# A change to a kernel

A Trainium2 kernel in raw Bass. Each change is traced through the code before it is run; then its result is given, and at the end why.

## The inputs

From the reference program:

~~~python
D_MODEL = 2048
BATCH = 1
SEQ = 256
DEPTH = 1
CONV_CH = 1024
CONV_K = 31
N_HEADS = 8
QK_NOPE = 128
QK_ROPE = 64
V_HEAD = 128
QK_HEAD = QK_NOPE + QK_ROPE
Q_LORA = 768
KV_LORA = 512
ATTN_CH = N_HEADS * V_HEAD
MIX_WIDTH = CONV_CH + ATTN_CH
IN_COLS = 2 * CONV_CH + Q_LORA + KV_LORA + QK_ROPE
ROPE_THETA = 10000.0
Q_BLOCK = 128
D_FF = ((8 * D_MODEL // 3 + 255) // 256) * 256
EPS = 1e-6
POOL_WIDTH = D_MODEL // 2
POOL_WINDOWS = (2, 4, 8, 16)
POOL_GROUP = POOL_WIDTH // len(POOL_WINDOWS)
LRU_WIDTH = D_MODEL // 2
LRU_HEADS = 8
LRU_HEAD_DIM = LRU_WIDTH // LRU_HEADS
CONV_WIDTH = 4
LRU_C = 8.0
MIX_WIDTH_2 = POOL_WIDTH + LRU_WIDTH
IN_PROJ_WIDTH = POOL_WIDTH + 2 * LRU_WIDTH
PEER_HEADS = 8
PEER_N_KEYS = 128
PEER_N_EXPERTS = PEER_N_KEYS * PEER_N_KEYS
PEER_D_KEY = 256
PEER_HALF = PEER_D_KEY // 2
PEER_TOPK = 16
PEER_CHUNK = 128
_drawn_inputs = setup_inputs
def setup_inputs(seed=0):
    out = dict(first_inputs(seed))
    for name, value in second_inputs(seed + 1).items():
        if name != "x":
            out[name + "_2"] = value
    return out
def setup_inputs(seed=0):
    import zlib
    import numpy as np
    out = dict(_drawn_inputs(seed))
    spreads = {}
    factors = {'conv_ln_b': 3.154,
     'norm1_g_2': 3.928,
     'pool_b_2': 7.617,
     'pool_scale_2': 18.987,
     'conv_b_2': 12.506,
     'gate_a_b_2': 64.0,
     'gate_x_b_2': 50.406,
     'norm2_g_2': 30.272,
     'norm_f_g_2': 7.851}
    for name, (base, spread) in spreads.items():
        noise = np.random.default_rng([zlib.crc32(name.encode()), seed]).standard_normal(out[name].shape)
        drawn = base * np.exp(spread * noise) if base else spread * noise
        out[name] = __import__('jax').numpy.asarray(drawn.astype(out[name].dtype))
    for name, factor in factors.items():
        out[name] = (out[name] * factor).astype(out[name].dtype)
    return out
~~~

## The kernel

This version passes the check below. Parts that the changes do not touch are left out, as marked.

~~~python
from contextlib import ExitStack
import numpy as np
import concourse.bass as bass
from concourse import mybir
ALU = mybir.AluOpType
ACT = mybir.ActivationFunctionType
AX = mybir.AxisListType
F32 = mybir.dt.float32
F32R = mybir.dt.float32r
I32 = mybir.dt.int32
U32 = mybir.dt.uint32
P = 128
S = 256
TT = S // P
D = 2048
DT = D // P
# ... lines 17 to 26 left out
EPS = 1e-6
# ... lines 28 to 33 left out
LCONV = 4
PH = 8
NKEY = 128
TOPK = 16
HSLOTS = TT * TOPK
SLOTS = PH * HSLOTS
NEG = -3.0e38
HROWS = PH * TOPK
# ... lines 42 to 47 stand in the diff
    sums = [("v", t, n, k) for t in range(TT) for n in range(PH) for k in range(TOPK)]
    order, taken, first = [], 0, 2 * TOPK
    for j, what in enumerate(products):
        order.append(what)
        if (j + 1 - first) * EARLY >= (taken + 1) * (PRODUCTS - first):
            order.append(sums[taken])
            taken += 1
    return order + sums[taken:]
# ... lines 56 to 66 stand in the diff
ROWS_FREE = {2: 1, 8: 2, 20: 4, 24: 5, 31: 6, 37: 7, 43: PH}
ROWS_ALL = 24
ROWS_FROM = {21: 3, 22: 3}
ROWS_SIGNAL = [*range(18), *ROWS_LEFT[SCATTERED][0:6]]
def row_buffers():
    before, uses, count, plan = {}, {}, {}, []
    ring, base = [], 0
    for j, what in enumerate(ROW_ORDER):
        if j in ROWS_AT:
            turn = (j - base) % len(ring) if ring else 0
            kept = [b for b in [*ring[turn:], *ring[:turn]] if b not in ROWS_LEFT.get(j, ())]
            ring, base = [*ROWS_AT[j], *kept], j
        b = ring[(j - base) % len(ring)]
        signal = ROWS_SIGNAL[b]
        uses[signal] = uses.get(signal, 0) + 1
        user = row_user(*what)
        count[user] = count.get(user, 0) + 1
        plan.append((b, uses[signal], count[user], before.get(b, before.get(ROWS_FROM.get(b)))))
# ... lines 85 to 90 stand in the diff
def group_after(u, first):
    g, rest = divmod(u - first, 3)
    return g if rest == 0 and 0 <= g < GROUPS else None
RING = 4
TILE_HOMES = RING
UNIT = 2048
KU = 8
# ... lines 98 to 100 left out
def unit_plan():
    seq = [("in1", 26, True), ("kraw", 1, False), ("ukv", HEADS // 2, False), ("uq", HEADS, False), ("out1", 16, True)]
    for j, (_, n) in enumerate(CHUNKS):
# ... lines 104 to 108 left out
    for name, n, split in seq:
        unit[name], piece[name], plain[name] = len(free), n_piece, n_plain
        for _ in range(n):
# ... lines 112 to 136 left out
def param_columns():
    at, col = {}, 0
# ... lines 139 to 143 left out
def build(nc, A, out):
    PC, NPARAM = param_columns()
    with ExitStack() as ctx:
        def sem(name):
            return ctx.enter_context(nc.semaphore(name))
        base = -(-nc.sbuf_base // 64) * 64
        place = {}
        at = base
# ... lines 152 to 155 left out
        def sb(name, region, start, shape, dt=F32):
            return nc.alloc_sbuf_tensor_at(name, shape, dt, offset=place[region] + 4 * start)
# ... lines 158 to 168 left out
            t = sb(name, "rest", r_at[0], shape, dt)
# ... lines 170 to 173 left out
        ident = keep("ident", [P, P])
        ones = keep("ones", [P, P])
        choice_at = r_at[0]
# ... lines 177 to 179 left out
        turned_at = r_at[0]
# ... lines 181 to 183 left out
        small = keep("small", [P, 64])
        halfpi = keep("halfpi", [P, 1])
        iota = keep("iota", [P, P])
# ... lines 187 to 189 left out
        dots = keep("dots", [P, SLOTS])
        sq_sum_at = r_at[0]
        sq_sum = keep("sq_sum", [P, 2, S])
        sq_r_at = r_at[0]
# ... lines 194 to 214 left out
        silu = sb("silu", "arena", 2 * HCH * S, [P, 2, S])
        hid = sb("hid", "arena", 2 * HCH * S + 2 * S, [P, 2, S])
        LPAD = LCONV - 1
        p_u = sb("p_u", "arena", 0, [P, 8, WMAX + S])
        l_x = sb("l_x", "arena", 2176, [P, 8, LPAD + S])
        l_i = sb("l_i", "arena", 2176, [P, 8, S])
        l_gelu = sb("l_gelu", "arena", 4248, [P, 8, S])
        l_xc = sb("l_xc", "arena", 6296, [P, 8, S])
        win = sb("win", "arena", 8344, [P, WMAX + S])
        win2 = sb("win2", "arena", 8616, [P, WMAX + S])
        edge = sb("edge", "arena", 8888, [P, len(POOL_WINDOWS), WMAX])
# ... lines 226 to 228 left out
        acc = sb("acc", "arena", 0, [P, TT, D])
        keysT = sb("keysT", "tmp", 0, [P, 2 * PH, NKEY])
        gain_d = sb("gain_d", "arena", TT * D + 2 * PH * NKEY, [P, D])
        W0 = UNIT0["out2"] + 16
        ring = [("raw", (W0 + m) % RING * UNIT) for m in range(4)]
        homes = [("res", 0), ("res", D), ("tmp", D), ("arena", 2 * D), ("arena", 4 * D), ring[0]]
        homes += [("whi", 0), ("whi", D), ("wlo", 0), ("xlo", 0), ("xlo", D), ("wlo", D), ring[1]]
        homes += [ring[2], ring[3], ("mix", 0), ("mix", D), ("tmp", 0)]
        row = [sb(f"row{n}", region, start, [P, D]) for n, (region, start) in enumerate(homes)]
        homes = [("xhi", 0), ("xhi", GATHERED), ("xhi", 2 * GATHERED), ("arena", 2 * D + 2 * GATHERED),
                 ("arena", 2 * D), ("arena", 2 * D + GATHERED)]
        homes = [homes[m] for m in (0, 1, 2, 4, 5, 3)]
# ... lines 241 to 252 stand in the diff
        wq_homes += [("xlo", 0), ("xlo", D), ("wlo", D), *ring[1:]]
        wq = [sb(f"wq{m}", region, start, [P, KU, 2, P]) for m, (region, start) in enumerate(wq_homes)]
        qh = sq_r
        sc = [sb(f"sc{t}", "xhi", t * 2 * PH * NKEY, [P, PH, 2, NKEY]) for t in range(TT)]
        work = sb("work", "spare", 0, [P, 2, NKEY])
        cand = sb("cand", "spare", 256, [P, TOPK * TOPK])
        cand2 = sb("cand2", "spare", 512, [P, TOPK * TOPK])
        top_v = sb("top_v", "spare", 768, [P, 2, TOPK])
        top_i = sb("top_i", "spare", 800, [P, 2, TOPK], U32)
        top_f = sb("top_f", "spare", 832, [P, 2, TOPK])
        ctop = sb("ctop", "spare", 864, [P, TOPK])
        cpos = sb("cpos", "spare", 880, [P, TOPK], U32)
        cposi = sb("cposi", "spare", 896, [P, 2, TOPK], I32)
        cposf = sb("cposf", "spare", 928, [P, 2, TOPK])
        pl_all = ctx.enter_context(nc.psum_tensor("pl", [P, 2048], F32))
        pg_all = ctx.enter_context(nc.psum_tensor("pg", [P, 2048], F32))
        pl = [pl_all[:, n * 512:(n + 1) * 512] for n in range(4)]
        pg = [pg_all[:, n * 512:(n + 1) * 512] for n in range(4)]
        def parts(pair):
            v = pl_all[:, pair * 1024:(pair + 1) * 1024].rearrange("p (f h s) -> p f h s", f=2, h=2)
# ... lines 273 to 364 left out
        wq_in += [s for s in [sem(f"wq_in{n}") for n in range(1, PH)] for _ in range(2)]
# ... lines 366 to 374 left out
        gain_in = sem("gain_in")
# ... lines 376 to 380 left out
        row_added = sem("row_added")
        row_summed = sem("row_summed")
# ... lines 383 to 385 left out
        hot_used = sem("hot_used")
        spread_ready = sem("spread_ready")
        tile_full = slot_full
        tile_used = sem("tile_used")
        dense_done = sem("dense_done")
        sums_ready = sem("sums_ready")
        diag_ready = sem("diag_ready")
        y_ready = sem("y_ready")
# ... lines 394 to 397 left out
        fin_sq = sem("fin_sq")
# ... lines 399 to 430 left out
        def _(sp):
            for c in range(4):
                sp.dma_start(res[:, 4 * c:4 * c + 4, :], A["x"][:, 4 * c:4 * c + 4, :]).then_inc(x_in[c], 16)
            sp.dma_start(par[:], A["par"]).then_inc(par_in, 16)
            def slot_free(unit, i=None, step=0):
                if unit < RING:
                    return
                split, count = FREE[unit - RING]
                s = w_lo if split else plain_used
                if i is None:
                    sp.wait_ge(s, count)
                else:
                    sp.wait_ge(s, i * step + (count - step))
            def split_unit(unit, src, k=KU):
                dst = raw[:, unit % RING, 0:k * CG].rearrange("p (k c) -> p k c", k=k)
                sp.dma_start(dst, src).then_inc(slot_full[unit % RING], 16)
# ... lines 447 to 465 left out
            for u in range(UNIT0["kraw"] + 1):
                slot_free(u)
                sp.dma_start(raw[:, u % RING, :], A["w_in"][u]).then_inc(slot_full[u % RING], 16)
                if u == 3:
                    sp.dma_start(angle[:].bitcast(I32), A["positions"].broadcast_to([P, S])).then_inc(pos_in, 16)
            for n in range(HEADS // 2):
# ... lines 472 to 474 left out
                sp.dma_start(plain(u, KVT, c), block_of(A["w_ukv"], 0, KVT, n * c, c)).then_inc(slot_full[u % RING], 16)
            for m in range(HEADS):
# ... lines 477 to 479 left out
                for a in range(2):
                    for at, c, m in ((a * NOPE, 0, NOPE), (2 * NOPE + a * ROPE, NOPE, ROPE)):
                        src = block_of(A["w_uq"], half * QLT // 2, QLT // 2, (2 * n + a) * QK + c, m)
                        sp.dma_start(w[:, :, at:at + m], src).then_inc(slot_full[u % RING], 16)
# ... lines 484 to 487 left out
            for m in range(4):
                u = UNIT0["in2a"] + m
                slot_free(u)
                split_unit(u, block_of(A["w_in_2"], m // 2 * KU, KU, IN2_COLS[m % 2]))
            for n in range(2, 8):
                group(UNIT0["in2a"] + 2 * n, A["w_in_2"], IN2_COLS[n])
            for n, w in enumerate(("gate_a_w_2", "gate_x_w_2")):
                u = UNIT0["gates"] + n
                slot_free(u)
                sp.dma_start(plain(u, 8, P), A[w][0].rearrange("h p c -> p h c")).then_inc(slot_full[u % RING], 16)
            for n in range(8, 12):
                if n == 11:
                    u = UNIT0["pool"]
                    slot_free(u)
                    sp.dma_start(plain(u, 4, 2, 2 * P), A["pool_w_2"][0].rearrange("g (k p) c -> p g k c", p=P))\
                        .then_inc(slot_full[u % RING], 16)
                group(in2_unit(n), A["w_in_2"], IN2_COLS[n])
            groups(UNIT0["out2"], 4, [(A["w_out_2"], j * CG, 2 * CG, 0, KU) for j in range(2)])
            sp.wait_ge(lru_y, 8)
            sp.dma_start(gain_d[:], A["norm2_g_2"].broadcast_to([P, D])).then_inc(zgain_in, 16)
            sp.wait_ge(pool_done, 4)
            sp.dma_start(keysT[:], A["peer_keys_2"]).then_inc(keys_in, 16)
            for m in range(15):
                if 3 <= m < 7:
                    slot_free(W0 + m - 3)
                elif m == 7:
                    sp.wait_ge(piece_used, PIECE0["out2"] + 32)
                elif m >= 13:
                    sp.wait_ge(wq_used, 3)
# ... lines 517 to 529 stand in the diff
                    sp.dma_start(out[0, t * P:(t + 1) * P, q * 512:(q + 1) * 512], acc[:, t, q * 512:(q + 1) * 512])\
                        .then_inc(stored, 16)
            sp.wait_ge(stored, 4 * 16 * TT)
        @block.gpsimd
        def _(pool):
            steps = [0]
            def link(ins):
                steps[0] += 1
                ins.then_inc(const_step, 1)
                pool.wait_ge(const_step, steps[0])
            nc.gpsimd.memset(ones[:], 1.0).then_inc(const_ready, 1)
            link(nc.gpsimd.memset(ident[:], 0.0))
            nc.gpsimd.affine_select(out=ident[:], in_=ident[:], compare_op=ALU.not_equal, fill=1.0, base=0,
# ... lines 543 to 560 left out
            nc.gpsimd.memset(halfpi[:], float(np.pi / 2)).then_inc(const_ready, 1)
# ... lines 562 to 584 left out
            for j, (table, t, n, k) in enumerate(ROW_ORDER):
                b, _, _, before = ROW_PLAN[j]
                if j == 0:
                    pool.wait_ge(sel_first, 1)
                elif (table == "u" and k == 0) or j == 8:
                    pool.wait_ge(sel_ready, t * PH + n + 1)
# ... lines 591 to 594 left out
                if before:
                    user, count = before
                    pool.wait_ge(used_by[user], count)
                at = t * HROWS + n * TOPK + k
# ... lines 599 to 602 left out
        def _(pe):
            mm = nc.tensor.matmul
# ... lines 605 to 614 left out
            def wide_total(name):
# ... lines 616 to 623 left out
                mm(pnorm, ones[:], last[:, 1, :], start=False, stop=True).then_inc(norm_sum, 1)
# ... lines 625 to 655 left out
            def group(piece, banks, rest=None, **k):
                half_group(piece, 0, banks, **k)
                if rest:
                    pe.wait_ge(*rest)
                half_group(piece + 2, 1, banks, **k)
            PAIRS = (pl[0:2], pl[2:4])
            def two_groups(piece, arriving, name, apart=True):
                for x in range(KU):
                    if x % 2 == 0:
                        pe.wait_ge(x_lo, SPLITS[arriving] + x // 2 + 1)
                    for q in range(4):
# ... lines 667 to 670 left out
                        if apart:
                            last = mm(pl[q], w, x_split[:, x].rearrange("p h s -> p (h s)"), start=(x == 0), stop=False,
                                      skip_group_check=True)
# ... lines 674 to 679 left out
                for q in range(4):
                    n = piece + q
                    pe.wait_ge(w_lo, n + 1)
                    for x in range(KU):
                        last = mm(pl[q][:, 0:S], wlo[:, n % 4, x, :], x_split[:, x, 0, :], start=False, stop=False,
                                  skip_group_check=True)
# ... lines 686 to 707 left out
            mm(pg[0][:, 0:1], freq_row[0:1, :], ones[0:1, 0:1], start=True, stop=True).then_inc(freq_done, 1)
# ... lines 709 to 733 left out
            def head_queries(n, half):
# ... lines 735 to 742 left out
                for a in (2, 0, 1):
                    for t in range(QLT // 2):
                        k = half * QLT // 2 + t
                        bank = pg[0][:, 0:S] if a == 2 else pl[n % 2][:, a * S:(a + 1) * S]
                        last = mm(bank, w[:, t, a * NOPE:(a + 1) * NOPE], q_lat[:, k, :], start=(k == 0 and a != 1), stop=(k == QLT - 1),
                                  skip_group_check=True)
# ... lines 749 to 751 left out
            def rotate(n):
                pe.wait_ge(q_ready, 2 * (n + 1 if n < 2 else n) + 1)
                pe.wait_ge(rot_read, n + 1)
                mm(pg[0][:, S:2 * S], rotT[:], q_pe[:, n, :], start=(n != 2), stop=True, skip_group_check=True).then_inc(rot_done, 1)
# ... lines 756 to 759 left out
            mm(pg[2][:, S:2 * S], rotT[:], k_raw[:], start=True, stop=True).then_inc(rot_done, 1)
# ... lines 761 to 796 left out
            def values(hd):
# ... lines 798 to 801 left out
                mm(pg[1 + hd % 2][:, P:S], v_tok[:, 1, v], probT[:, b + S:b + S + P], start=False, stop=True,
                   skip_group_check=True).then_inc(o_done, 1)
# ... lines 804 to 903 left out
            def queries(n, halves=(0, 1), tokens=range(TT), done=wq_used):
                bank, cols, width = pl[n % 2], tokens[0] * P, len(tokens) * P
# ... lines 906 to 931 left out
            def token_rows(t):
                pe.wait_ge(norm_inv, NI["n2"] + 1)
                for m in range(4 * t, 4 * t + 4):
# ... lines 935 to 941 left out
                    bank = pg[f4] if t == 0 else pl[3 - m % 2]
                    for f in range(4):
                        last = nc.tensor.transpose(bank[:, f * P:(f + 1) * P],
                                                   res[:, f4 * 4 + f, t * P:(t + 1) * P], ident[:])
# ... lines 946 to 951 left out
            for t in range(TT):
                last = nc.tensor.transpose(pl[3][:, t * P:(t + 1) * P], rstd[:, t * P:(t + 1) * P], ident[:])
# ... lines 954 to 961 left out
            for n in range(2, PH):
                queries(n)
                if n > 2:
                    peer_scores(n - 1)
            peer_scores(PH - 1)
            def add_row(t, n, k):
                b, use, at, _ = ROW_PLAN[ROW_AT["v", t, n, k]]
                pe.wait_ge(diag_ready, at)
# ... lines 970 to 976 stand in the diff
                if t:
                    pe.wait_ge(spread_ready, GROUPS)
                for m, src in enumerate((choice[:, t, 0, :], choice[:, t, 1, :], dots[:, t * HROWS:(t + 1) * HROWS])):
                    last = nc.tensor.transpose(pl[0][:, m * P:(m + 1) * P], src, ident[:])
                last.then_inc(turned_done, 1)
            def spread_group(t, g):
                n = t * GROUPS + g
# ... lines 984 to 992 stand in the diff
                for t in range(TT):
                    for c, width in ((0, 512), (512, DENSE - 512)):
                        last = mm(pg_all[:, t * 1024 + c:t * 1024 + c + width], spread[t][:, m, :],
# ... lines 996 to 1011 stand in the diff
                if u == TURNED:
                    turn(0)
                g = group_after(u, TURNED + 8)
                if g is not None:
                    spread_group(0, g)
# ... lines 1017 to 1031 stand in the diff
            def copy(o, i):
                return nc.scalar.activation(o, i, ACT.Copy)
            def four(bank):
                return bank[:].rearrange("p (a b) -> p a b", a=4)
            def two(bank):
                return bank[:].rearrange("p (a b) -> p a b", a=2)
            def norm_squares(n, src, sq):
                tiles = NORMS[n][1]
                for t in range(0, tiles, 4):
                    e = min(t + 4, tiles)
                    activation(sq[:, t:e, :], src[:, t:e, :], ACT.Square).then_inc(norm_sq, 1)
            def norm_root(n):
# ... lines 1044 to 1046 left out
                activation(rstd[:], invms[:], ACT.Sqrt).then_inc(norm_rstd, 1)
            def weights_hi(unit, piece, k=KU, i=None, step=0, halves=(0, 1), after=None, parts=(0, 1)):
                for half in halves:
# ... lines 1050 to 1052 left out
                    for f in parts:
# ... lines 1054 to 1058 left out
                        copy(whi[:, n % 4, 0:k, :], w[:, :, f, :]).then_inc(w_hi, 1)
            def input_hi(ready, gain, unit, piece, after):
                def square(t):
                    activation(tmp[:, t:t + 2, :], res[:, t:t + 2, :], ACT.Square).then_inc(norm_sq, 1)
# ... lines 1063 to 1074 left out
            for c in range(4):
                act.wait_ge(x_in[c], 16)
                activation(tmp[:, 4 * c:4 * c + 4, :], res[:, 4 * c:4 * c + 4, :], ACT.Square).then_inc(norm_sq, 1)
# ... lines 1078 to 1082 left out
            for t in range(0, DT, 2):
                act.wait_ge(norm_out, t + 2)
                copy(xhi[:, t:t + 2, :], mix[:, t:t + 2, :]).then_inc(x_hi, 1)
# ... lines 1086 to 1105 left out
            for g in range(1, len(IN1_COLS)):
                weights_hi(UNIT0["in1"] + 2 * g, PIECE0["in1"] + 4 * g)
                in1_out(g - 1)
                if g == 2:
                    act.wait_ge(freq_done, 1)
                    copy(small[:, 32:33], pg[0][:, 0:1]).then_inc(freq_read, 1)
# ... lines 1112 to 1114 left out
                if g == 11:
# ... lines 1116 to 1118 left out
                    activation(cosT[:], cosT[:], ACT.Sin, bias=halfpi[:], scale=-1.0).then_inc(trig_ready, 1)
# ... lines 1120 to 1124 left out
            copy(k_raw[:], pl[2][:, 0:S]).then_inc(in1_ready, 1)
            norm_root(NI["q"])
            for n in range(HEADS // 2):
                act.wait_ge(plain_used, PLAIN0["ukv"] + n + 1)
                copy(k_nope[:, 2 * n:2 * n + 2, :], two(pl[n])).then_inc(kv_ready, 1)
                if n % 2:
                    for a in range(2):
                        copy(v_tok[:, a, n // 2 * 512:(n // 2 + 1) * 512], pg[a][:]).then_inc(kv_ready, 1)
            def queries_out(n):
                act.wait_ge(qpe_done, n + 1)
                copy(q_pe[:, n, :], pg[0][:, 0:S]).then_inc(q_ready, 1)
                act.wait_ge(plain_used, PLAIN0["uq"] + 2 * n + 2)
                copy(q_nope[:, 2 * n:2 * n + 2, :], two(pl[n % 2])).then_inc(q_ready, 1)
# ... lines 1138 to 1144 left out
            def exponentials(hd):
# ... lines 1146 to 1150 left out
                activation(prob[:, b:b + P], score[:, b:b + P], ACT.Exp, bias=small[:, m:m + 1],
                           accum_out=small[:, m + 2:m + 3]).then_inc(exp_ready, 1)
                activation(prob[:, b + P:b + 3 * P], score[:, b + P:b + 3 * P], ACT.Exp, bias=small[:, m + 1:m + 2],
                           accum_out=small[:, m + 3:m + 4]).then_inc(exp_ready, 1)
            def prob_out(hd):
# ... lines 1156 to 1158 left out
                copy(probT[:, hd % 2 * 512:hd % 2 * 512 + 3 * P], pg[1 + hd % 2][:, 0:3 * P]).then_inc(pT_ready, 1)
            def outputs(hd):
                act.wait_ge(o_done, hd + 1)
                copy(mix[:, 8 + hd, :], pg[1 + hd % 2][:, 0:S]).then_inc(o_ready, 1)
# ... lines 1163 to 1165 left out
            def out1_hi(t):
                copy(xhi[:, t:t + 2, :], mix[:, t:t + 2, :]).then_inc(x_hi, 1)
# ... lines 1168 to 1188 left out
            activation(sq_ln[:, 0:4, :], mix[:, 8:12, :], ACT.Square).then_inc(norm_sq, 1)
# ... lines 1190 to 1208 left out
            activation(sq_ln[:, 4:8, :], mix[:, 12:16, :], ACT.Square).then_inc(norm_sq, 1)
# ... lines 1210 to 1215 left out
            def gains(a, name, norm, g, i=None):
# ... lines 1217 to 1227 left out
            def layer(name, turns, copied, ready, src, sq, next_weights):
                u, n = UNIT0[name], PIECE0[name]
                def out(g, i=None):
                    done = n + 6 if g == 0 and i is None else n + 4 * (g + 1)
                    act.wait_ge(piece_used, done if i is None else i * 8 + done)
                    copy(two_tiles(src, g, i), parts(g % 2)[0]).then_inc(copied, 1)
                    act.wait_ge(ready, 3 + g if i is None else i * 2 + (3 + g))
                    activation(two_tiles(sq, g, i), two_tiles(src, g, i), ACT.Square).then_inc(norm_sq, 1)
# ... lines 1236 to 1249 left out
            for c, (t0, n) in enumerate(CHUNKS):
                u, pc = UNIT0[f"gu{c}"], PIECE0[f"gu{c}"]
                def gate_out(i=None):
# ... lines 1253 to 1255 left out
                    copy(silu[:], parts(0)[0]).then_inc(gate_copied, 1)
                    act.wait_ge(gate_scaled, pairs + 2 if i is None else i + (pairs + 2))
                    activation(silu[:], silu[:], ACT.Silu).then_inc(silu_ready, 1)
                def hidden_hi(at, i=None):
                    act.wait_ge(mul_ready, pairs + at + 2 if i is None else i + (pairs + at + 2))
                    d = hhi[:, 2 * at:2 * at + 2, :] if i is None else hhi[:, bass.ds(i * 2 + 2 * at, 2), :]
                    copy(d, hid[:]).then_inc(hid_hi, 1)
# ... lines 1263 to 1275 left out
                def down_squares(g, i=None):
# ... lines 1277 to 1279 left out
                    activation(two_tiles(mix, g, i), two_tiles(tmp, g, i), ACT.Square).then_inc(norm_sq, 1)
# ... lines 1281 to 1295 left out
            activation(small[:, 0:8], small[:, 0:8], ACT.Exp, scale=-1.0).then_inc(lam_exp, 1)
# ... lines 1297 to 1316 left out
            for hd in range(8):
                activation(l_m[:, hd, :], l_r[:, hd, :], ACT.Tanh, scale=small[:, 16 + hd:17 + hd]).then_inc(decay, 1)
            act.wait_ge(decay, 8)
            for hd in range(8):
                activation(l_r[:, hd, :], l_r[:, hd, :], ACT.Exp, scale=small[:, 8 + hd:9 + hd]).then_inc(decay, 1)
            in2_hi(10)
            gelu(9)
            for hd in range(8):
                act.wait_ge(mult_arg, hd + 1)
                activation(l_m[:, hd, :], l_m[:, hd, :], ACT.Sqrt).then_inc(mult_ready, 1)
# ... lines 1327 to 1330 left out
            for t in range(0, DT, 4):
                act.wait_ge(*((pool_y, t + 4) if t < 8 else (lru_y, t - 4)))
                copy(xhi[:, t:t + 4, :], mix[:, t:t + 4, :]).then_inc(x_hi, 1)
# ... lines 1334 to 1336 left out
            def query_squares(g, i=None):
# ... lines 1338 to 1341 left out
                activation(sq_r[:, g % 2], two_tiles(res, g, i), ACT.Square).then_inc(norm_sq, 1)
# ... lines 1343 to 1355 left out
            def late_query_weights(m):
                nc.scalar.dma_start(wq[m][:].rearrange("p k f c -> p (k f c)"), A["peer_wq_2"][m]).then_inc(wq_in[m], 16)
            def query_copy(n, tokens=range(TT), done=wq_used, ready=wq_ready):
# ... lines 1359 to 1362 left out
                copy(qh[:, n % 2, :, c], pl[n % 2].rearrange("p (f s) -> p f s", f=2)[:, :, c]).then_inc(ready, 1)
            def score_copy(n, tokens=range(TT)):
                act.wait_ge(sc_done, 1 if n == 0 and tokens[0] == 0 else n + 2)
                bank = four(pl[2 + n % 2])
                for t in tokens:
                    copy(sc[t][:, n], bank[:, 2 * t:2 * t + 2]).then_inc(sc_ready, 1)
            def gate_exp(t, n):
                act.wait_ge(sel_max, t * PH + n + 1)
                at = t * HROWS + n * TOPK
                g = gate[:, at:at + TOPK]
                activation(g, g, ACT.Exp, scale=small[:, 56 + t:57 + t]).then_inc(sel_exp, 1)
# ... lines 1374 to 1377 left out
            def weight_matrix(t, n, k):
                at = ROW_PLAN[ROW_AT["v", t, n, k]][2]
                if k <= 1:
                    act.wait_ge(weight_ready, t * PH // 2 + n // 2 + 1)
                if at > 4:
                    act.wait_ge(row_added, at - 4)
                c = t * HROWS + n * TOPK + k
                activation(diag[:, (at - 1) % 4, :], ident[:], ACT.Copy, scale=dots[:, c:c + 1]).then_inc(diag_ready, 1)
            def final_root(t):
                act.wait_ge(fin_inv, t + 1)
                activation(small[:, 36 + t:37 + t], small[:, 34 + t:35 + t], ACT.Sqrt).then_inc(fin_rstd, 1)
# ... lines 1389 to 1391 left out
            copy(small[:, 56:56 + TT], pl[3][:, 0:TT * P].rearrange("p (t c) -> p t c", t=TT)[:, :, 0]).then_inc(rstd_tok, 1)
            for m in range(8):
                act.wait_ge(tok_T, m + 1)
                t, f4 = m // 4, m % 4
                copy(acc[:, t, f4 * 512:(f4 + 1) * 512], pg[f4] if t == 0 else pl[3 - m % 2]).then_inc(tok_r, 1)
# ... lines 1397 to 1401 left out
            for n in range(3, PH):
# ... lines 1403 to 1411 left out
            score_copy(PH - 1)
            def turned_copy(t):
                act.wait_ge(turned_done, t + 1)
                copy(turned[:], pl[0][:, 0:3 * P].rearrange("p (m c) -> p m c", m=3)).then_inc(turned_ready, 1)
            def spread_copy(t, g):
                act.wait_ge(hot_used, t * GROUPS + g + 1)
                bank = pg[0] if t and g % 2 else pl[0]
# ... lines 1419 to 1425 stand in the diff
                i = u // TOPK
                if k == 0 and i % 2 == 0 and i >= 4:
                    gelu_dots(i // 2 - 1)
                if k == 9 and 2 <= i + 1 < 2 * PH:
                    gate_exp(*divmod(i + 1, PH))
                if u == TURNED:
                    turned_copy(0)
                g = group_after(u, TURNED + 8)
                if g is not None:
# ... lines 1435 to 1459 stand in the diff
            steps = [0]
            def link(ins):
                steps[0] += 1
                ins.then_inc(dve_step, 1)
                dve.wait_ge(dve_step, steps[0])
            def norm_inverse(n, d):
                dve.wait_ge(norm_sum, n + 1)
                link(V.tensor_scalar(meansq[:], pnorm, 1.0 / d, EPS, ALU.mult, ALU.add))
# ... lines 1468 to 1478 left out
            def weights_lo(unit, piece, k=KU, i=None, step=0, between=None, halves=(0, 1), early=False, parts=(0, 1)):
                for half in halves:
# ... lines 1481 to 1592 left out
            def head_scores(hd):
# ... lines 1594 to 1605 left out
                V.tensor_scalar(small[:, m:m + 2], small[:, 48:50], -1.0, None, ALU.mult).then_inc(s_max, 1)
# ... lines 1607 to 1703 left out
            for c, (t0, n) in enumerate(CHUNKS):
# ... lines 1705 to 1711 left out
                def multiply(at, i=None):
# ... lines 1713 to 1715 left out
                    dve.wait_ge(piece_used, pc + 8 * at + 8 if i is None else i * 8 + (pc + 8 * at + 8))
# ... lines 1717 to 1771 left out
            V.scalar_tensor_tensor(small[:, 0:8], lam, -1.0, lam, ALU.mult, ALU.max).then_inc(lam_abs, 1)
# ... lines 1773 to 1819 left out
            def pool_group(g):
                w = POOL_WINDOWS[g]
                dve.wait_ge(in2_ready, 2 + 4 + g + 1)
                for f in (2 * g, 2 * g + 1):
                    cur, other, spare, step = p_u[:, f, :], win[:], win2[:], 1
                    while step < w:
                        link(V.tensor_tensor(other[:, step:], cur[:, step:], cur[:, 0:WMAX + S - step], ALU.add))
                        cur, other, spare, step = other, spare, other, 2 * step
# ... lines 1828 to 1874 left out
            def out2_out(g, i=None):
# ... lines 1876 to 1883 left out
                gains = par[:, t:t + 2] if i is None else par[:, bass.ds(i * 4 + t, 2)]
# ... lines 1885 to 1918 left out
            def choose(t, n):
# ... lines 1920 to 1923 left out
                at = t * HROWS + n * TOPK
                V.tensor_tensor(gate[:, at:at + TOPK], ctop[:], ctop[:, 0:1].broadcast_to([P, TOPK]), ALU.subtract)\
                    .then_inc(sel_max, 1)
                link(V.tensor_copy(cposf[:], cposi[:]))
                full = [P, TOPK, TOPK]
                j16 = iota16.unsqueeze(1).broadcast_to(full)
                picks = [c_[:].rearrange("p (k j) -> p k j", k=TOPK) for c_ in (cand, cand2)]
                for half in range(2):
                    last = V.tensor_tensor(picks[half], wide(cposf[:, half, :], 2, full), j16, ALU.is_equal)
                link(last)
                for half in range(2):
                    last = V.tensor_tensor(picks[half], picks[half], wide(top_f[:, half, :], 1, full), ALU.mult)
                link(last)
                for half in range(2):
                    last = V.tensor_reduce(choice[:, t, half, n * TOPK:(n + 1) * TOPK], picks[half], AX.X, ALU.add)
                link(last)
                first, second = (choice[:, t, half, n * TOPK:(n + 1) * TOPK] for half in range(2))
                V.scalar_tensor_tensor(expert[:, at:at + TOPK], first, float(NKEY), second, ALU.mult, ALU.add).then_inc(sel_ready, 1)
                dve.wait_ge(sel_ready, t * PH + n + 1)
            def product(t, n, k):
                b, use, _, _ = ROW_PLAN[ROW_AT["u", t, n, k]]
                at = t * HROWS + n * TOPK + k
# ... lines 1946 to 1976 stand in the diff
                dve.wait_ge(dense_done, 1)
                a = acc[:, t, 0:DENSE]
                V.tensor_tensor(a, a, pg_all[:, t * 1024:t * 1024 + DENSE], ALU.add).then_inc(y_ready, 1)
            def row_weights(pair):
                first = pair * 2 * TOPK
                s2 = small[:, 8 * (pair % 2):8 * (pair % 2) + 2]
                g3 = gate[:, first:first + 2 * TOPK].rearrange("p (s k) -> p s k", k=TOPK)
                dve.wait_ge(sel_exp, 2 * pair + 2)
                link(V.tensor_reduce(s2, g3, AX.X, ALU.add))
                link(V.reciprocal(s2, s2))
                link(V.tensor_tensor(g3, g3, wide(s2, 2, [P, 2, TOPK]), ALU.mult))
                dve.wait_ge(act_ready, pair + 1)
# ... lines 1989 to 1995 stand in the diff
                dve.wait_ge(fin_rstd, t + 1)
                for q in range(4):
                    c = slice(q * 512, (q + 1) * 512)
                    V.scalar_tensor_tensor(acc[:, t, c], acc[:, t, c], small[:, 36 + t:37 + t], pl_all[:, c], ALU.mult, ALU.mult)\
                        .then_inc(fin_out, 1)
            def experts(n_first, n_last, halves, done):
                m = slice(n_first, n_last)
# ... lines 2003 to 2006 left out
                full = [P, n_last - n_first, TOPK]
                for half in range(2):
                    last = V.tensor_tensor(halves[half], wide(cposf[:, half, m], 2, full),
                                           iota16.unsqueeze(1).broadcast_to(full), ALU.is_equal)
                link(last)
                for half in range(2):
                    last = V.tensor_tensor(halves[half], halves[half], wide(top_f[:, half, :], 1, full), ALU.mult)
                link(last)
                for half in range(2):
                    last = V.tensor_reduce(choice[:, 0, half, m], halves[half], AX.X, ALU.add)
                link(last)
                V.scalar_tensor_tensor(expert[:, m], choice[:, 0, 0, m], float(NKEY), choice[:, 0, 1, m], ALU.mult, ALU.add)\
# ... lines 2019 to 2026 left out
            V.tensor_tensor(gate[:, 0:TOPK], ctop[:], ctop[:, 0:1].broadcast_to([P, TOPK]), ALU.subtract).then_inc(sel_max, 1)
# ... lines 2028 to 2032 left out
            V.scalar_tensor_tensor(z_tok[:], z_tok[:], small[:, 56:57], gain_d[:], ALU.mult, ALU.mult).then_inc(z_ready, 1)
            dve.wait_ge(z_ready, 1)
            for i in range(2 * PH):
                t, n = divmod(i, PH)
                if i == PH:
                    dve.wait_ge(tok_r, 8)
                    dve.wait_ge(dot_done, HROWS)
                    V.scalar_tensor_tensor(z_tok[:], acc[:, 1, :], small[:, 57:58], gain_d[:], ALU.mult, ALU.mult)\
                        .then_inc(z_ready, 1)
                    dve.wait_ge(z_ready, 2)
                for k in range(TOPK):
# ... lines 2044 to 2046 left out
                    if k == (3 if i else 8) and i + 1 < 2 * PH:
                        best_keys(*divmod(i + 1, PH))
                    if k == (6 if i else 10) and i + 1 < 2 * PH:
                        choose(*divmod(i + 1, PH))
                    g = group_after(i * TOPK + k, TURNED + 4)
                    if g is not None:
                        hot_group(0, g)
            row_weights(PH - 1)
# ... lines 2055 to 2072 stand in the diff
        'gate_a_w_2', 'gate_x_w_2', 'w_out_2', 'norm2_g_2', 'peer_wq_2', 'peer_keys_2', 'peer_u_2', 'peer_v_dense',
        'peer_v_rows', 'norm_f_g_2']
def laid_out(inputs):
    a = {name: np.asarray(v) for name, v in inputs.items()}
    def block(w, k0, k, c, width):
        return w[k0 * P:(k0 + k) * P, c:c + width].reshape(k, P, width).transpose(1, 0, 2)
    a["x"] = a["x"][0].T.reshape(DT, P, S).transpose(1, 0, 2)
    a["conv_w_lo"], a["conv_w_hi"] = a["conv_w"][:, 0:16], a["conv_w"][:, 16:CONV_K]
# ... lines 2081 to 2087 left out
    a["peer_wq_2"] = np.stack([block(w, m % 2 * KU, KU, m // 2 * CG, CG).reshape(P, UNIT) for m in range(2 * PH)])
    a["peer_keys_2"] = np.concatenate([a[name][0].transpose(2, 0, 1) for name in ("peer_keys1_2", "peer_keys2_2")], 1)
    v = a["peer_v_2"][0]
    a["peer_v_dense"] = v[:, 0:DENSE].reshape(NKEY, NKEY, DENSE).transpose(1, 0, 2)
    a["peer_v_rows"] = v[:, DENSE:]
# ... lines 2093 to 2107 left out
~~~

## The check

Each version is built for the chip and then run in the instruction-level simulator with its race detector on. The run must end, and the outputs must be finite and agree with the reference within bounds. A version can fail by a data race, a semaphore race, a deadlock, NaN or inf, wrong values, a read of memory that it has not written, or a refusal by the build. The simulator fills memory that was never written with NaN and refuses most reads of bytes that still belong to an earlier tile. The race detector takes semaphore waits and drains, with what follows from them, as order. Queue order serves between TensorE's matmuls and transposes, except in the row-tile case below; on another engine it does not order a compute instruction's write after an earlier compute instruction's read, whatever the distance. It also counts as data races, when nothing orders them, two engines on one PSUM bank and 32-partition quadrant, reads included; two matmuls from different row tiles of one tiling mode into one bank and quadrant; and two Pool instructions in which different Q7 cores both read or both write the same 16 partitions, the cores being counted from each operand's start partition. A wait on an engine's compute instruction covers its earlier compute instructions. Most reads of SBUF or PSUM bytes last written under another tensor's name are refused, padding included.

## Change 1, to the kernel above

~~~diff
--- before.py
+++ after.py
@@ -42,6 +42,7 @@
 DENSE = 768
 GATHERED = D - DENSE
 EARLY = 100
+ADDED_ROWS = 111
 PRODUCTS = TT * HROWS
 def row_order():
     products = [("u", t, n, k) for t in range(TT) for n in range(PH) for k in range(TOPK)]
@@ -56,11 +57,13 @@
 def row_user(table, t, n, k):
     if table == "u":
         return "dot"
-    return "sum" if t else "add"
+    return "add" if t * HROWS + n * TOPK + k < ADDED_ROWS else "sum"
 ROW_ORDER = row_order()
 ROW_AT = {what: j for j, what in enumerate(ROW_ORDER)}
 SCATTERED = ROW_AT["u", 1, 0, 8]
 LATER = PRODUCTS + EARLY
+ADDED_END = PRODUCTS + ADDED_ROWS
+SUMMED_ROWS = PRODUCTS - ADDED_ROWS
 ROWS_AT = {0: range(2), 2: range(2, 4), 8: range(4, 6), 20: range(6, 7), 24: range(7, 9), 31: range(9, 11), 37: range(11, 13),
            43: range(13, 17), SCATTERED: range(17, 18), LATER: range(18, 24)}
 ROWS_LEFT = {SCATTERED: (4, 5, 6, 7, 8, 11, 12, 13, 14), LATER: range(18)}
@@ -85,6 +88,7 @@
         before[b] = (user, count[user])
     return plan
 ROW_PLAN = row_buffers()
+GAIN_AT = 48
 GROUP = 4
 GROUPS = P // GROUP
 TURNED = TOPK * (PH + 1)
@@ -241,12 +245,15 @@
         row += [sb(f"row{len(row) + n}", region, start, [P, GATHERED]) for n, (region, start) in enumerate(homes)]
         choice = sb("choice", "rest", choice_at, [P, TT, 2, HROWS])
         turned = sb("turned", "rest", turned_at, [P, 3, P])
-        hot_a = sb("hot_a", "arena", 4 * D, [P, 2, GROUP, NKEY])
-        hot_b = sb("hot_b", "arena", 4 * D + 2 * GROUP * NKEY, [P, 2, GROUP, NKEY])
+        hot_homes = [("arena", 4 * D), ("arena", 4 * D + 2 * GROUP * NKEY), ("rest", sq_r_at)]
+        hot_a = [sb(f"hot_a{m}", region, start, [P, GROUP, NKEY]) for m, (region, start) in enumerate(hot_homes)]
+        hot_b = [sb(f"hot_b{m}", region, start + GROUP * NKEY, [P, GROUP, NKEY]) for m, (region, start) in enumerate(hot_homes)]
+        HOTS = len(hot_homes)
         spread = [sb(f"spread{t}", region, 0, [P, NKEY, P]) for t, region in enumerate(("raw", "xlo"))]
-        tile_homes = [("rest", sq_r_at), ("spare", 0), ("arena", 4 * D), ("arena", 4 * D + DENSE)]
+        tile_homes = [("spare", 0), ("rest", sq_r_at), ("arena", 4 * D), ("arena", 4 * D + DENSE)]
         v_tile = [sb(f"v_tile{m}", region, start, [P, DENSE]) for m, (region, start) in enumerate(tile_homes)]
-        gain_row = sb("gain_row", "arena", 4 * D, [P, D])
+        gain_homes = [("arena", 4 * D + 2 * DENSE), ("rest", choice_at), ("rest", turned_at), ("rest", sq_sum_at)]
+        gain_row = [sb(f"gain_row{q}", region, start, [P, 512]) for q, (region, start) in enumerate(gain_homes)]
         scrap = sb("scrap", "raw", 0, [P, TT, D])
         diag = sb("diag", "rest", sq_sum_at, [P, 4, P])
         wq_homes = [("tmp", D), ("arena", 2 * D), ("arena", 4 * D), *ring, ("whi", 0), ("whi", D), ("wlo", 0)]
@@ -517,13 +524,16 @@
                 sp.dma_start(wq[m][:].rearrange("p k f c -> p (k f c)"), A["peer_wq_2"][m]).then_inc(wq_in[m], 16)
             sp.wait_ge(sel_ready, TT * PH)
             for m in range(NKEY):
-                if m == 2:
+                if m == 1:
                     sp.wait_ge(hot_used, TT * GROUPS)
                 elif m >= TILE_HOMES:
                     sp.wait_ge(tile_used, m - TILE_HOMES + 1)
+                if m == GAIN_AT:
+                    sp.wait_ge(row_added, ADDED_ROWS)
+                    gains = A["norm_f_g_2"].rearrange("(q a n) -> q a n", q=4, a=1)
+                    for q in range(4):
+                        sp.dma_start(gain_row[q][0:1, :], gains[q]).then_inc(gain_in, 16)
                 sp.dma_start(v_tile[m % TILE_HOMES][:], A["peer_v_dense"][m]).then_inc(tile_full[m % TILE_HOMES], 16)
-            sp.wait_ge(tile_used, NKEY)
-            sp.dma_start(gain_row[0:1, :], A["norm_f_g_2"].rearrange("(a n) -> a n", a=1)).then_inc(gain_in, 16)
             for t in range(TT):
                 for q in range(4):
                     sp.wait_ge(fin_out, 4 * t + q + 1)
@@ -970,7 +980,7 @@
                 pe.wait_ge(row_full[b], 16 * use)
                 for c, width in ((DENSE, 256), (1024, 512), (1536, 512)):
                     last = mm(pl_all[:, c:c + width], diag[:, (at - 1) % 4, :], row[b][:, c - DENSE:c - DENSE + width],
-                              start=False, stop=(n, k) == (PH - 1, TOPK - 1), skip_group_check=True)
+                              start=at == 1, stop=at == ADDED_ROWS, skip_group_check=True)
                 last.then_inc(row_added, 1)
             def turn(t):
                 pe.wait_ge(weight_ready, PH // 2 * (t + 1))
@@ -984,9 +994,10 @@
                 pe.wait_ge(hot_ready, n + 1)
                 if g > t:
                     pe.wait_ge(spread_ready, n - t)
+                a, b = hot_a[n % HOTS], hot_b[n % HOTS]
                 bank = pg[0] if t and g % 2 else pl[0]
                 for c in range(GROUP):
-                    last = mm(bank[:, c * NKEY:(c + 1) * NKEY], hot_a[:, n % 2, c, :], hot_b[:, n % 2, c, :], start=True, stop=True)
+                    last = mm(bank[:, c * NKEY:(c + 1) * NKEY], a[:, c, :], b[:, c, :], start=True, stop=True)
                 last.then_inc(hot_used, 1)
             def dense(m):
                 pe.wait_ge(tile_full[m % TILE_HOMES], tile_landed(m))
@@ -996,16 +1007,14 @@
                                   v_tile[m % TILE_HOMES][:, c:c + width], start=(m == 0), stop=(m == NKEY - 1), skip_group_check=True)
                 last.then_inc(tile_used, 1)
             def gain_rows():
-                pe.wait_ge(gain_in, 16)
+                pe.wait_ge(gain_in, 64)
                 pe.wait_ge(sums_ready, 1)
                 for q in range(4):
-                    last = mm(pl[q], ones[0:1, :], gain_row[0:1, q * 512:(q + 1) * 512], start=True, stop=True)
+                    last = mm(pl[q], ones[0:1, :], gain_row[q][0:1, :], start=True, stop=True)
                 last.then_inc(gain_ready, 1)
             pe.wait_ge(sc_ready, 2 * PH)
-            for c, width in ((DENSE, 256), (1024, 512), (1536, 512)):
-                mm(pl_all[:, c:c + width], ident[:], acc[:, 0, c:c + width], start=True, stop=False, skip_group_check=True)
             u = 0
-            for table, t, n, k in ROW_ORDER[:LATER + 12]:
+            for table, t, n, k in ROW_ORDER[:LATER]:
                 if table == "v":
                     add_row(t, n, k)
                     continue
@@ -1017,15 +1026,16 @@
                 u += 1
             turn(1)
             for g in range(GROUPS):
-                if g % 2 == 0:
-                    add_row(*ROW_ORDER[LATER + 12 + g // 2][1:])
                 spread_group(1, g)
+                if g % 3 == 1:
+                    add_row(*ROW_ORDER[LATER + g // 3][1:])
             pe.wait_ge(spread_ready, TT * GROUPS)
             for m in range(NKEY):
                 dense(m)
+                if m == NKEY - 16:
+                    gain_rows()
             pe.wait_ge(tile_used, NKEY)
             pe.sem_inc(dense_done, 1)
-            gain_rows()
         @block.scalar
         def _(act):
             activation = nc.scalar.activation
@@ -1419,7 +1429,7 @@
                 copy(spread[t][:, :, g * GROUP:(g + 1) * GROUP].rearrange("p i c -> p c i"),
                      bank[:].rearrange("p (c i) -> p c i", c=GROUP)).then_inc(spread_ready, 1)
             u = 0
-            for table, t, n, k in ROW_ORDER[:LATER + 12]:
+            for table, t, n, k in ROW_ORDER[:LATER]:
                 if table == "v":
                     weight_matrix(t, n, k)
                     continue
@@ -1435,25 +1445,25 @@
                     spread_copy(0, g)
                 u += 1
             gelu_dots(PH - 1)
-            activation(small[:, 60:61], halfpi[:], ACT.Sqrt)
+            for j in range(2):
+                weight_matrix(*ROW_ORDER[LATER + j][1:])
             turned_copy(1)
             for g in range(GROUPS):
-                if g % 2 == 0:
-                    weight_matrix(*ROW_ORDER[LATER + 12 + g // 2][1:])
+                if g % 3 == 1 and LATER + g // 3 + 2 < ADDED_END:
+                    weight_matrix(*ROW_ORDER[LATER + g // 3 + 2][1:])
                 spread_copy(1, g)
-            act.wait_ge(row_added, HROWS)
-            copy(acc[:, 0, DENSE:], pl_all[:, DENSE:]).then_inc(sums_ready, 1)
+            activation(small[:, 60:61], halfpi[:], ACT.Sqrt)
+            def square(t, c, at):
+                activation(scrap[:, t, c], acc[:, t, c], ACT.Square, accum_out=small[:, at:at + 1]).then_inc(fin_sq, 1)
             act.wait_ge(sums_ready, 1)
-            act.wait_ge(y_ready, 1)
-            activation(scrap[:, 0, :], acc[:, 0, :], ACT.Square, accum_out=small[:, 32:33]).then_inc(fin_sq, 1)
-            act.wait_ge(y_ready, 2)
-            activation(scrap[:, 1, 0:DENSE], acc[:, 1, 0:DENSE], ACT.Square, accum_out=small[:, 40:41]).then_inc(fin_sq, 1)
-            final_root(0)
-            for m in range(2):
-                c = slice(DENSE + m * GATHERED // 2, DENSE + (m + 1) * GATHERED // 2)
-                act.wait_ge(row_summed, HROWS + m)
-                activation(scrap[:, 1, c], acc[:, 1, c], ACT.Square, accum_out=small[:, 41 + m:42 + m]).then_inc(fin_sq, 1)
-            final_root(1)
+            square(0, slice(DENSE, D), 41)
+            act.wait_ge(row_summed, SUMMED_ROWS)
+            square(1, slice(DENSE, D), 43)
+            for t in range(TT):
+                act.wait_ge(y_ready, t + 1)
+                square(t, slice(0, DENSE), 40 + 2 * t)
+            for t in range(TT):
+                final_root(t)
         @block.vector
         def _(dve):
             V = nc.vector
@@ -1946,31 +1956,34 @@
                 dve.wait_ge(row_full[b], 16 * use)
                 V.tensor_tensor_reduce(row[b][:], row[b][:], z_tok[:], 1.0, 0.0, ALU.mult, ALU.add, dots[:, at:at + 1])\
                     .then_inc(dot_done, 1)
-            def sum_row(n, k):
-                b, use, count, _ = ROW_PLAN[ROW_AT["v", 1, n, k]]
-                at = HROWS + n * TOPK + k
+            def sum_row(t, n, k):
+                b, use, count, _ = ROW_PLAN[ROW_AT["v", t, n, k]]
+                at = t * HROWS + n * TOPK + k
                 dve.wait_ge(row_full[b], 16 * use)
                 if count > 1:
                     dve.wait_ge(row_summed, count - 1)
-                halves = 2 if count == HROWS else 1
-                for m in range(halves):
-                    c, w = m * GATHERED // halves, GATHERED // halves
-                    a = acc[:, 1, DENSE + c:DENSE + c + w]
-                    V.scalar_tensor_tensor(a, row[b][:, c:c + w], dots[:, at:at + 1], a, ALU.mult, ALU.add).then_inc(row_summed, 1)
+                a = acc[:, t, DENSE:]
+                V.scalar_tensor_tensor(a, row[b][:, 0:GATHERED], dots[:, at:at + 1], a, ALU.mult, ALU.add).then_inc(row_summed, 1)
+            def add_sums():
+                dve.wait_ge(row_added, ADDED_ROWS)
+                dve.wait_ge(row_summed, HROWS - ADDED_ROWS)
+                a = acc[:, 0, DENSE:]
+                V.tensor_tensor(a, a, pl_all[:, DENSE:], ALU.add).then_inc(sums_ready, 1)
             def hot_group(t, g):
                 n = t * GROUPS + g
                 if n == 0:
                     dve.wait_ge(row_added, sum(ROW_ORDER[j][0] == "v" for j in range(SCATTERED)))
                 if g == 0:
                     dve.wait_ge(turned_ready, t + 1)
-                if n >= 2:
-                    dve.wait_ge(hot_used, n - 1)
+                if n >= HOTS:
+                    dve.wait_ge(hot_used, n - HOTS + 1)
+                a, b = hot_a[n % HOTS], hot_b[n % HOTS]
                 full = [P, GROUP, NKEY]
-                V.tensor_tensor(hot_a[:, n % 2], iota[:].unsqueeze(1).broadcast_to(full),
+                V.tensor_tensor(a[:], iota[:].unsqueeze(1).broadcast_to(full),
                                 wide(turned[:, 0, g * GROUP:(g + 1) * GROUP], 2, full), ALU.is_equal)
                 for c in range(GROUP):
                     token = g * GROUP + c
-                    last = V.tensor_scalar(hot_b[:, n % 2, c, :], iota[:], turned[:, 1, token:token + 1],
+                    last = V.tensor_scalar(b[:, c, :], iota[:], turned[:, 1, token:token + 1],
                                            turned[:, 2, token:token + 1], ALU.is_equal, ALU.mult)
                 last.then_inc(hot_ready, 1)
             def add_dense(t):
@@ -1989,7 +2002,9 @@
                 w = slice(first, first + 2 * TOPK)
                 V.tensor_tensor(dots[:, w], gate[:, w], dots[:, w], ALU.mult).then_inc(weight_ready, 1)
             def final_scale(t):
-                link(V.tensor_scalar(small[:, 34 + t:35 + t], small[:, 32 + t:33 + t], 1.0 / D, EPS, ALU.mult, ALU.add))
+                total = small[:, 34 + t:35 + t]
+                link(V.tensor_tensor(total, small[:, 40 + 2 * t:41 + 2 * t], small[:, 41 + 2 * t:42 + 2 * t], ALU.add))
+                link(V.tensor_scalar(total, total, 1.0 / D, EPS, ALU.mult, ALU.add))
                 V.reciprocal(small[:, 34 + t:35 + t], small[:, 34 + t:35 + t]).then_inc(fin_inv, 1)
             def final_rows(t):
                 dve.wait_ge(gain_ready, 1)
@@ -2055,18 +2070,16 @@
             dve.wait_ge(weight_ready, PH)
             for g in range(GROUPS):
                 hot_group(1, g)
-            for n in range(PH):
-                for k in range(TOPK):
-                    sum_row(n, k)
-                    if (n, k) == (PH - 1, 7):
-                        add_dense(0)
-                        add_dense(1)
-                    if (n, k) == (PH - 1, 11):
-                        dve.wait_ge(fin_sq, 1)
-                        final_scale(0)
-            dve.wait_ge(fin_sq, 4)
-            link(V.tensor_reduce(small[:, 33:34], small[:, 40:43], AX.X, ALU.add))
-            final_scale(1)
+            for table, t, n, k in ROW_ORDER[ADDED_END:]:
+                sum_row(t, n, k)
+                if (t, n, k) == (1, 0, 7):
+                    add_sums()
+            dve.wait_ge(row_summed, SUMMED_ROWS)
+            for t in range(TT):
+                add_dense(t)
+            for t in range(TT):
+                dve.wait_ge(fin_sq, 3 + t)
+                final_scale(t)
             final_rows(0)
             final_rows(1)
 _INS = ['x', 'positions', 'par', 'w_in', 'w_uq', 'w_ukv', 'w_out', 'w_gate', 'w_up', 'w_down', 'w_in_2', 'pool_w_2',
~~~

### Trace

1. The hunks, in order.
   - Constants: `ADDED_ROWS = 111`, `ADDED_END = 367`, `SUMMED_ROWS = 145`, `GAIN_AT = 48`. `row_user` splits "add" from "sum" at row 111.
   - Buffers: three hot pairs, the third at `sq_r_at`. `tile_homes` 0 and 1 swap. `gain_row` becomes four pieces of 512 words. `scrap` and `spread` stay where they were.
   - SP: the `hot_used` wait moves to m == 1, and the gain loads move to m == 48.
   - PE: the seeding matmuls go, with `start=at == 1`. The loop runs to `LATER`, rows are added at g % 3 == 1, and `gain_rows` runs inside the dense loop.
   - ScalarE: new `weight_matrix` places. Four `square` calls replace the copy and the old squares.
   - VectorE: `sum_row` for both t, `add_sums`, hot indices, `final_scale`, and a new tail.

2. Do the row counts agree?
   - PRODUCTS = 256 and HROWS = 128. At j = 255 the test is 224·100 >= 100·224, so 100 sums are interleaved and LATER = 356.
   - PE adds 100 rows in the loop, then one at g = 1, 4, ..., 31, which is 11 more. The total is 111.
   - ScalarE makes j = 0 and 1 before `turned_copy(1)`, then j = 2..10 at g = 1..25, also 11.
   - VectorE takes `ROW_ORDER[367:]`, 145 rows with one increment each, which matches `SUMMED_ROWS`.

3. Can the diag ring deadlock?
   - ScalarE at g = 3i+1 makes at = 103+i and waits for `row_added` >= 99+i. PE reaches that count at g = 3(i−2)+1 or earlier.
   - PE at g = 3i+1 needs diag number 101+i. ScalarE made it at g = 3(i−2)+1, or before the loop.
   - Trips i = 0, 4 and 8 all look backwards only. No cycle forms.

4. Row buffers after LATER: b = 18 + (j−356) % 6. Row j = 362 reuses buffer 18 after ("add", 101). Row j = 367 uses buffer 23 after ("add", 106), and j = 373 uses it after ("sum", 1). The counts come from the same `row_user` on both sides. VectorE issues every `hot_group(1, g)` before its first sum, so PE can reach 111 before `add_sums` needs it.

5. PSUM.
   - Added rows write `pl_all` from column 768, which is the upper half of bank 1 and banks 2 and 3. With `start=at == 1` each of the three banks gets its own first clear.
   - `turn` and the spreads use `pl[0]`, and `pg[0]` for odd g of t = 1, so no bit of banks 1 to 3 is cleared midway.
   - The old seed is replaced by the add in `add_sums`, which has one PSUM input, as the Trainium skill's PSUM page requires of VectorE.
   - Could `gain_rows` overwrite banks that `add_sums` reads? `pe.wait_ge(sums_ready, 1)` puts it after. Bank 0's last spread reader is covered by `pe.wait_ge(spread_ready, TT * GROUPS)`.

6. Hot buffers. Group n reuses the slot of n−3 and waits for `hot_used` n−2, which covers n−3. The third pair is 1024 words over `qh`. Its readers, the scores, precede `turn(0)` on PE, and `turned_ready` follows that.

7. Tiles. Tile 0 now goes to "spare" once `sel_ready` is 16, after the last choice. Tile 1 goes to `sq_r_at` after all 64 hot groups, and tiles 2 and 3 follow on the same queue. Their arena words 4D to 4D+1536 are then free of hot reads.

8. Gains. Piece 0 sits at 4D+1536, beside tile 3. Pieces 1 to 3 lie on `choice`, `turned` and `diag`. `row_added` >= 111 covers the diag reads, and the earlier `hot_used` wait covers the transposes and hot groups. Piece 2 needs 512 words where `turned` needs 384, and the lines that size that home are left out. The wait for 64 is the full total of four DMAs. Only partition 0 is loaded and only partition 0 is read.

9. The squares on ScalarE: what do their outputs overwrite?
   - `square` writes `scrap[:, t, c]`, and `scrap` is `sb("scrap", "raw", 0, [P, TT, D])`.
   - `spread[0]` is also at "raw", 0, with shape [P, 128, 128]. Row m lies at words 128m to 128m+127.
   - `square(0, slice(DENSE, D), 41)` writes words 768 to 2047, which are m = 6..15 of `spread[0]`.
   - `square(1, slice(DENSE, D), 43)` writes words 2816 to 4095, which are m = 22..31.
   - `dense(m)` reads `spread[t][:, m, :]` for m = 0..127.

10. Is the dense reading over before those squares?
   - The first square waits for `sums_ready` 1. `add_sums` raises it after `row_added` 111 and `row_summed` 17, issued after the 25th summed row.
   - Row 111 is added after `spread_group(1, 31)`, before `dense(0)` on PE. So it says nothing of any dense matmul.
   - The summed rows wait for `row_full`. Pool waits on the earlier users of a row buffer. No printed wait on this path names `tile_used` or `dense_done`.
   - The second square waits only for `row_summed` 145, with the same gap.
   - Before the change, the first write of `scrap` came after `act.wait_ge(y_ready, 1)`, and `add_dense` waits for `dense_done`. That wait is now only in front of the low-column squares.
   - PE reads and ScalarE writes are on separate queues. The architecture page of the Trainium skill says engines synchronise only through semaphores, so these accesses are unordered.

11. Could timing hide it? The detector goes by order. Dense matmuls 6..15 wait on tiles, while the sums wait on row DMAs, and nothing relates the two. If ScalarE came first, PE would also read square values, or bytes under the name `scrap`, in place of spread weights.

12. The rest of the tail. `fin_sq` 3 covers small columns 40 and 41, and 4 covers 42 and 43. `final_scale` links its add before the scale. `add_dense` keeps its `dense_done` wait. `gain_rows` at m = 112 depends on SP's m = 48 wait for `row_added` 111, already reached before dense. All of these close.

13. Weighing. The one fault found is the early squares writing `scrap` over `spread[0]` while dense matmuls read it. It exists on every schedule, because no semaphore orders the two. A refused read of `scrap` bytes, or wrong sums, would need a particular timing. The forecast is a data race in SBUF between ScalarE's square and TensorE's dense reads.

Verdict before the run: it fails with a data race (chance of passing: 4 in 100).

### Result

The version failed with a data race.

~~~text
RaceCondition: Single-core race (core 0)
WRITE(scrap_146) without proper synchronization with prior op READ(spread0_136) which is PE instruction #8991, but this WRITE is only synchronized with PE instructions through #8957.
Prior Instruction I-8605 :  PE Matmult out=[dt.float32@pg_set+512:[[2048, 128], [1, 256]]] in=[dt.float32@v_tile0_138_set+512:[[768, 128], [1, 256]], dt.float32@spread0_136_set+1024:[[16384, 128], [1, 128]]] start_tensor_calc=False stop_tensor_calc=False tile_size=(128, 128) tile_position=(0, 0) 
Current Instruction I-11237 : ACT Activation wait:S[sums_ready]>=1 out=[dt.float32@scrap_146_set+768:[[4096, 128], [1, 1280]], dt.float32@small_65_set+41:[[64, 128], [1, 1]]] in=[dt.float32@acc_101_set+768:[[4096, 128], [1, 1280]], 0, 1, 0] func=ActivationFunctionType.Square  update:S[fin_sq]++1
~~~

## Trying a fix

Steps 9 and 10 found this: the write at `scrap_146_set+768`, 1280 words, is `square(0, slice(DENSE, D), 41)`, and the read at `spread0_136_set+1024` is `dense(8)`. Its wait, `sums_ready`, reaches PE only through #8957, short of #8991.

~~~diff
--- before.py
+++ after.py
@@ -1457,4 +1457,5 @@
                 activation(scrap[:, t, c], acc[:, t, c], ACT.Square, accum_out=small[:, at:at + 1]).then_inc(fin_sq, 1)
             act.wait_ge(sums_ready, 1)
+            act.wait_ge(tile_used, D * TT // P)
             square(0, slice(DENSE, D), 41)
             act.wait_ge(row_summed, SUMMED_ROWS)
~~~

All of `scrap` is 4096 words, rows 0 to 31 of `spread[0]`; 32 counts of `tile_used` end their reads, and later dense rows lie beyond it. Both high squares follow the wait and still need not await `dense_done`. Later increments follow the counted ones on TensorE. No dense matmul needs these squares, so no deadlock forms. A second fault could hide behind the first, such as the unprinted space for `gain_row[2]` at `turned_at`. Chance of passing: 87 in 100.

The patched version passed the check.

The run confirms that the added order closes the race and that no check objects to the rest; the patched version was not run on a chip. It is a cure: the reads end before the bytes change. The high squares give up overlap with the first 32 dense tiles. The first square touches only rows 6 to 15, so a count of 16 would do there. The space for `gain_row[2]` stays unprinted.

## Why change 1 failed

The deciding rule is the one from the architecture page of the Trainium skill: engines run in parallel and synchronise only through semaphores. Before the change, `act.wait_ge(y_ready, 1)` stood ahead of every `scrap` write, and `add_dense` waits for `dense_done`.

On a chip, an early square could replace weights that the matmuls still need (not run).

The trace in hindsight. The forecast was right, and steps 9 and 10 decided it. Step 10's counts recount: 128 − 111 = 17, and 17 + 8 = 25 sums before `add_sums`. Step 8 left the room for gain piece 2 open because the sizing lines are left out; the pass of the patched version shows no check objecting to it. Step 6 leaned on left-out lines for the size of `qh` and the reads of the scores, and step 10 on printed waits alone for Pool. No second fault showed.

To carry over. When work is moved ahead of a wait, list every buffer it reads or writes, scratch outputs included, and check which other tensors share those bytes and whether the remaining order still puts the work after the earlier writes of what it reads and after the earlier reads and writes of what it writes.
